# A change to a kernel

A Trainium2 kernel in raw Bass. Each change is traced through the code before it is run; then its result is given, and at the end why.

## The inputs

From the reference program:

~~~python
D_MODEL = 1024
BATCH = 1
SEQ = 256
DEPTH = 2
GRID_W = 64
CTX_LEN = 256
F_GROUPS = 4
F_GROUP_DIM = D_MODEL // 8
F_WIDTH = F_GROUPS * F_GROUP_DIM
HEAD_DIM = 64
N_HEADS = (D_MODEL // 2) // HEAD_DIM
N_KV_HEADS = N_HEADS // 4
GQ = N_HEADS // N_KV_HEADS
Q_WIDTH = N_HEADS * HEAD_DIM
KV_WIDTH = N_KV_HEADS * HEAD_DIM
KV_START = F_WIDTH + Q_WIDTH
MIX_IN = F_WIDTH + Q_WIDTH + 2 * KV_WIDTH
MIX_OUT = F_WIDTH + Q_WIDTH
Q_BLOCK = 128
ROPE_THETA = 10000.0
AXIS_ROT_DIM = HEAD_DIM // 2
ATTN_SCALE = HEAD_DIM ** -0.5
D_INNER = 2 * D_MODEL
SSM_HEAD_DIM = 64
N_SSM_HEADS = D_INNER // SSM_HEAD_DIM
N_GROUPS = 4
HEADS_PER_GROUP = N_SSM_HEADS // N_GROUPS
D_STATE = 128
D_CONV = 5
CONV_PAD = D_CONV // 2
CONV_DIM = D_INNER + 2 * N_GROUPS * D_STATE
SSM_IN = D_INNER + CONV_DIM + 2 * N_SSM_HEADS
CHUNK = 128
DT_MIN = 0.001
DT_MAX = 0.1
A_MIN = 1.0
A_MAX = 16.0
D_FF = 2816
N_EXPERTS = 8
TOP_K = 2
D_FF_EXPERT = 3584
N_EVEN = (DEPTH + 1) // 2
N_ODD = DEPTH // 2
~~~

The reference program's inputs, by name, type and shape:

~~~text
x: float32 [1, 256, 1024]
c: float32 [1, 1024]
ctx: float32 [1, 256, 1024]
c_ctx: float32 [1024]
ada_w: float32 [2, 1024, 6144]
ada_b: float32 [2, 6144]
norm_w: float32 [2, 4, 1024]
mix_in_w: float32 [1, 1024, 1280]
q_norm_w: float32 [1, 64]
k_norm_w: float32 [1, 64]
mix_out_w: float32 [1, 1024, 1024]
ffn_gu_w: float32 [1, 1024, 5632]
ffn_down_w: float32 [1, 2816, 1024]
ssm_in_w: float32 [1, 1024, 5184]
ssm_conv_w: float32 [1, 5, 3072]
ssm_conv_b: float32 [1, 3072]
ssm_dt_bias: float32 [1, 2, 32]
ssm_a_log: float32 [1, 2, 32]
ssm_d: float32 [1, 32]
ssm_norm_w: float32 [1, 2048]
ssm_out_w: float32 [1, 2048, 1024]
router_w: float32 [1, 1024, 8]
moe_gu_w: float32 [1, 8, 1024, 7168]
moe_down_w: float32 [1, 8, 3584, 1024]
~~~

## The kernel

This version passes the check below. Parts that the changes do not touch are left out, as marked.

~~~python
from contextlib import ExitStack
import numpy as np
import concourse.bass as bass
from concourse import mybir
P = 128
D_MODEL = 1024
SEQ = 256
CTX_LEN = 256
GRID_W = 64
F_GROUPS = 4
F_GROUP_DIM = D_MODEL // 8
F_WIDTH = F_GROUPS * F_GROUP_DIM
# ... lines 13 to 16 left out
MIX_IN = F_WIDTH + Q_WIDTH + 2 * N_KV * HEAD_DIM
# ... lines 18 to 30 left out
KC = D_MODEL // P
LAT, CTX = (0, 1), (2, 3)
NBLK = 4
# ... lines 34 to 36 left out
SPL = 4
UCOL = 256
ACOL = 2 * UCOL
N_ADA = 2 * 6 * D_MODEL // ACOL
ADA_FIRST = 2 * D_MODEL // ACOL
U_MIXIN = MIX_IN // UCOL
U_MIXOUT = D_MODEL // UCOL
FFN_STEPS = D_FF // UCOL
MCOL = 512
MOE_STEPS = D_FF_EXPERT // MCOL
# ... lines 47 to 49 left out
S_MIXIN = 0
S_MIXOUT = S_MIXIN + U_MIXIN
S_FFN = S_MIXOUT + U_MIXOUT
# ... lines 53 to 84 left out
def shape_constants():
# ... lines 86 to 110 left out
    first = np.concatenate([pos, ch, rope], axis=1).astype(np.float32)
    return c, first
N_FIRST = 4 * SEQ + 2 * P + 128
def build(nc, A, out):
    es = ExitStack()
    with es:
# ... lines 117 to 120 left out
        bank = [es.enter_context(nc.psum_tensor(f"bank{i}", [P, 512], F32)) for i in range(8)]
# ... lines 122 to 124 left out
        xh_t = sb("xh_t", [P, KC * 512], F32R)
        xl_t = sb("xl_t", [P, KC * 512], F32R)
# ... lines 127 to 131 left out
        ada = sb("ada", [P, 2, 48, 2])
        moda = sb("moda", [P, 4, KC, 2])
        gatec = sb("gatec", [P, 4, KC, 2])
        sc = sb("sc", [P, KC, 32])
# ... lines 136 to 141 left out
        xh = xh_t[:, :].rearrange("p (k n) -> p k n", k=KC)
        xl = xl_t[:, :].rearrange("p (k n) -> p k n", k=KC)
# ... lines 144 to 152 left out
        class Arena:
            def __init__(self, base=0, mem=ar, size=AR):
                self.at, self.mem, self.size = base, mem, size
            def take(self, n):
                a = self.mem[:, self.at:self.at + n]
                self.at += n
                assert self.at <= self.size, self.at
# ... lines 160 to 168 left out
        px = v3(m0.take(NBLK * MIX_IN), NBLK)
        first = m0.take(N_FIRST)
        dpos = v3(first[:, 0:4 * SEQ], 2)
        dch = v3(first[:, 4 * SEQ:4 * SEQ + 2 * P], 2)
        rope = first[:, 4 * SEQ + 2 * P:N_FIRST].rearrange("p (t b n) -> p t b n", t=2, b=2)
# ... lines 174 to 180 left out
        assert m1.at <= base0 + 3 * D_MODEL
        m2 = Arena(vec_at)
        qT = m2.take(NBLK * 512).rearrange("p (b c n) -> p b c n", b=NBLK, c=4)
# ... lines 184 to 186 left out
        kdup = v3(rtmp[:, 0:NBLK * 256], NBLK)
# ... lines 188 to 197 left out
        y = v3(m4.take(NBLK * D_MODEL), NBLK)
        m5 = Arena(m4.at)
        grow = [m5.take(D_MODEL) for _ in range(4)]
        sg = [m5.take(UCOL) for _ in range(2)]
        hb = [m5.take(UCOL) for _ in range(2)]
        ptmp = m5.take(D_MODEL)
        pjunk = m5.take(D_MODEL)
        assert m5.at <= AR - D_MODEL
        s0 = Arena(0)
# ... lines 207 to 224 left out
        assert sx.at == UNIT
# ... lines 226 to 242 left out
        xgh, xgl = (v3(a[:, 0:KC * P], KC) for a in (xh_t, xl_t))
# ... lines 244 to 273 left out
        lin_evac = sem("lin_evac")
# ... lines 275 to 284 left out
        dt_v, dt_e, dt_a, dt_t, dt_x = (sem(n) for n in ("dt_v", "dt_e", "dt_a", "dt_t", "dt_x"))
        pr_copy, cv_v, cv_acc, cv_out, tr_t, tr_copy, cb_t, cb_m = (
            sem(n) for n in ("pr_copy", "cv_v", "cv_acc", "cv_out", "tr_t", "tr_copy", "cb_t", "cb_m"))
        zs_done = sem("zs_done")
        xe_ready, st_t, st_v, st_done = (sem(n) for n in ("xe_ready", "st_t", "st_v", "st_done"))
        xdt_ready, bc_t, ce_exp, sg_ready, mt_exp, mt_ready, ce_ready, yy_t = (
            sem(n) for n in ("xdt_ready", "bc_t", "ce_exp", "sg_ready", "mt_exp", "mt_ready", "ce_ready", "yy_t"))
        gy_v, gy_done, gq_done, gn_t, gn_copy, gn_rms, gn_rstd, gf_v, gf_hi, gf_done = (
            sem(n) for n in ("gy_v", "gy_done", "gq_done", "gn_t", "gn_copy", "gn_rms", "gn_rstd", "gf_v", "gf_hi", "gf_done"))
        lg_t, rt_v, rt_e, rt_t, rt_done = (sem(n) for n in ("lg_t", "rt_v", "rt_e", "rt_t", "rt_done"))
        slot_ready, gat_t, gat_mod, gat_hi, gat_lo, gs_ready, gs_t, gT_ready, cmb_t, cmb_add = (
            sem(n) for n in ("slot_ready", "gat_t", "gat_mod", "gat_hi", "gat_lo", "gs_ready", "gs_t", "gT_ready", "cmb_t", "cmb_add"))
        rw_hi, rw_lo, lg_rows, lg_copy = (sem(n) for n in ("rw_hi", "rw_lo", "lg_rows", "lg_copy"))
# ... lines 298 to 307 stand in the diff
        def slot(u):
            first_u, end_u = unit_of_split(S_DT), unit_of_split(S_SSMOUT)
            if u < first_u:
                return u % RAW
            return (u - first_u) % (RAW // 2) if u < end_u else (u - end_u) % RAW
        def raw_ada(a):
            s = slot(unit_of_ada(a))
            return raw[:, s:s + 2, :].rearrange("p s n -> p (s n)").rearrange("p (t n) -> p t n", t=KC)
        def rawv(u, t):
            return raw[:, slot(u), :].rearrange("p (t n) -> p t n", t=t)
        order_ffn = swiglu_order(FFN_STEPS)
        order_moe = moe_order(MOE_STEPS)
# ... lines 320 to 325 stand in the diff
        N_MLP, N_SSM, N_MOE = 4, 8, 12
        POSTS = ([(0, b // 2, b) for b in range(4)] + [(1, b // 2, b) for b in range(4)] +
                 [(2, 0, b) for b in range(2)] + [(3, 0, b) for b in range(2)])
        GROWS = [(0, 0), (0, 1), (1, 0), (1, 1), (2, 0), (3, 0)]
        def grow_tile(r):
            return grow[r] if r < 4 else mgrow[r - 4]
        def grow_bank(r, k):
            return bank[(0 if r in (2, 3) else 4) + 2 * (r % 2) + k]
        def grow_of(n):
            return GROWS.index(POSTS[n][:2])
        def post_src(n):
            b = POSTS[n][2]
            return y[:, b, :] if n < 8 else yout[:, b, :]
        def xn_of(n):
            return mxn[n % 2] if n >= N_MOE else xn[n % 2]
        def t32_of(n):
            return (mt32, mt32b)[n % 2] if n >= N_MOE else (t32, t32b)[n % 2]
        def mod_cols(m, s):
            l, w = m // 2, m % 2
            return moda[:, m, :, s], ada[:, l, 24 * w:24 * w + KC, s]
        AT_SCALE = HEAD_DIM ** -0.5
        ITERS = [("dft", i) for i in range(8)] + [("att", i) for i in range(32)]
        def at_info(i):
            s, b, h = i // 16, i // 8, i % 8
            return s, b, h, (0, 4) if s == 0 else (2, 2)
# ... lines 351 to 357 stand in the diff
        ssd_states = [(d, k, b) for d, bs in ((0, (2, 3, 0)), (1, (3, 2, 1))) for k, b in enumerate(bs)]
        NQ = len(ssd_idx)
        NST = len(ssd_states)
        SLOTS = 10
        USED = (2, 3, 4, 5, 6, 7, 9, 10, 10, 10)
        def split_by(g, k):
            return 2 * (S_GRP + g * GROUP_UNITS) + (USED[k - 1] if k else 0) + SPL
        LIN_MIXOUT = U_MIXIN * NBLK
        LIN_SSMOUT = LIN_MIXOUT + U_MIXOUT * NBLK
        RT_N = 1
        def is_pair_unit(s):
            return S_GRP <= s < S_SSMOUT and (s - S_GRP) % GROUP_UNITS == 0
        signals = {unit_of_ada(a): 16 for a in range(N_ADA)}
# ... lines 371 to 384 left out
        def _(sp):
            sp.dma_start(vb[0:64, :], A["norm_w"].rearrange("i n (k q) -> (i n k) q", q=P)).then_inc(ld_vec, 16)
            sp.dma_start(vb[64:80, :], A["ssm_norm_w"].rearrange("i (k q) -> (i k) q", q=P)).then_inc(ld_vec, 16)
            sp.dma_start(vb[80:88, :], A["c"].rearrange("i (k q) -> (i k) q", q=P)).then_inc(ld_vec, 16)
            sp.dma_start(vb[88:96, :], A["c_ctx"].rearrange("(k q) -> k q", q=P)).then_inc(ld_vec, 16)
            sp.dma_start(con[:, :], A["const"]).then_inc(ld_con, 16)
            sp.dma_start(va[0:96, :], A["ada_b"].rearrange("l (c q) -> (l c) q", q=P)).then_inc(ld_vec, 16)
            sp.dma_start(va[96:120, :], A["ssm_conv_b"].rearrange("l (c q) -> (l c) q", q=P)).then_inc(ld_vec, 16)
            sp.dma_start(vc[0:120, :], A["ssm_conv_w"].rearrange("l t (c q) -> (l t c) q", q=P)).then_inc(ld_vec, 16)
            owner = {}
            def free(u):
                if slot(u) in owner:
                    kind, n = owner[slot(u)]
                    if kind == "ada":
# ... lines 399 to 401 left out
            def load(u, kind, n, dst, src):
                free(u)
                sp.dma_start(dst, src).then_inc(raw_landed[slot(u)], 16)
                owner[slot(u)] = (kind, n)
            def load_ada(a0, a1):
                for a in range(a0, a1):
                    l, c = divmod(a, N_ADA // 2)
                    u = unit_of_ada(a)
                    free(u + 1)
                    load(u, "ada", a, raw_ada(a), wcols(A["ada_w"][l], c * ACOL, ACOL))
                    owner[slot(u + 1)] = ("ada", a)
            def load_cols(s, w, c0, n=UCOL):
                u = unit_of_split(s)
                load(u, "split", s, rawv(u, 8)[:, :, 0:n], wcols(w, c0, n))
            load_ada(0, 1)
            sp.dma_start(xres[:, :, :], A["x"].rearrange("o (b p) n -> p (o b) n", p=P)).then_inc(ld_x, 16)
# ... lines 418 to 429 stand in the diff
            for ps in range(2):
                for i, (k, j) in enumerate(order_ffn):
                    s = S_FFN + ps * FFN_N + i
                    if k == "d":
                        u = unit_of_split(s)
                        load(u, "split", s, rawv(u, 2),
                             dn[j * UCOL:(j + 1) * UCOL, :].rearrange("(t p) n -> p t n", p=P))
                    else:
                        load_cols(s, gu, j * UCOL + (D_FF if k == "u" else 0))
            w_in = A["ssm_in_w"][0]
            x0, b0, c0 = D_INNER, 2 * D_INNER, 2 * D_INNER + N_GROUPS * D_STATE
            load_cols(S_DT, w_in, D_INNER + CONV_DIM, 2 * N_SSM_HEADS)
            for g in range(N_GROUPS):
# ... lines 443 to 446 left out
                for i in range(2):
                    load_cols(s + 1 + i, w_in, x0 + g * 512 + i * UCOL)
                for i in range(2):
                    load_cols(s + 3 + i, w_in, g * 512 + i * UCOL)
                if g == 0:
                    sp.wait_ge(xsplit_done, N_SSM + 4)
                    for dst, src in ((dbias, A["ssm_dt_bias"].rearrange("l d h -> (l d h)")),
                                     (arow, A["ssm_a_log"].rearrange("l d h -> (l d h)")),
                                     (drow, A["ssm_d"][0])):
                        sp.dma_start(dst, src.partition_broadcast(P)).then_inc(ld_ssm, 16)
            for i in range(2 * U_MIXOUT):
# ... lines 458 to 462 left out
                load_cols(S_SSMOUT + i, A["ssm_out_w"][0][kh * D_MODEL:(kh + 1) * D_MODEL, :], q * UCOL)
            sp.wait_ge(gf_done, 4)
            sp.dma_start(rw, A["router_w"][0].rearrange("(t p) n -> p t n", p=P)).then_inc(ld_rw, 16)
            def expert_weights(e, it, first):
                gu = A["moe_gu_w"][0][bass.ds(e, 1)].rearrange("o k n -> (o k) n")
                dn = A["moe_down_w"][0][bass.ds(e, 1)].rearrange("o k n -> (o k) n")
                for i, (k, j, h) in enumerate(order_moe):
                    u = U_MOE + i
                    if first and i < RAW:
# ... lines 472 to 502 left out
        def _(pool):
# ... lines 504 to 508 left out
            for g in range(N_GROUPS):
                def scaled_x(dst, blk, scale, d, done):
                    a = d * N_SSM_HEADS + g * HPG
                    pool.tensor_tensor(dst.rearrange("p (h q) -> p h q", h=HPG),
# ... lines 513 to 557 left out
        def _(pe):
            mm = pe.matmul
            def tok3(o, a_hi, a_lo, w_hi, w_lo, first, last, group=True):
                kw = {} if group else {"skip_group_check": True}
                mm(o, a_hi, w_hi, start=first, stop=False, **kw)
                mm(o, a_hi, w_lo, start=False, stop=False, **kw)
                return mm(o, a_lo, w_hi, start=False, stop=last, **kw)
# ... lines 565 to 571 left out
            def ada_a(a):
                u = unit_of_ada(a)
                pe.wait_ge(raw_landed[slot(u)], landed[u])
                if a == 0:
                    pe.wait_ge(sc_ready, 2)
                if a > 0:
                    pe.wait_ge(ada_part, a)
                w = raw_ada(a)
                for k in range(KC):
                    for g in range(4):
                        m = mm(bank[6][32 * g:32 * g + 32, 0:P], sc[:, k, :], w[:, k, g * P:(g + 1) * P],
                               start=(k == 0), stop=(k == KC - 1), tile_position=(0, 32 * g))
                m.then_inc(ada_used, 1)
            def ada_b(a):
                pe.wait_ge(ada_part, a + 1)
                if a > 0:
                    pe.wait_ge(ada_done, a)
                mm(bank[7][:, 0:8], part, sel, start=True, stop=True).then_inc(ada_col, 1)
            pe.wait_ge(vec_cols, 3)
            def norm_t(n):
                pe.wait_ge(xn_ready, n + 1)
                if n >= 2:
                    pe.wait_ge(xmod_done, n - 1)
                for k in range(KC):
# ... lines 596 to 602 stand in the diff
                        pe.wait_ge(lo_ready, p + 1)
                        for b in range(NBLK):
                            if h == 0 and u >= 2:
# ... lines 606 to 615 stand in the diff
            norm_t(0)
            norm_t(1)
            for a in range(2, ADA_FIRST):
                ada_a(a)
                ada_b(a - 1)
            ada_b(ADA_FIRST - 1)
            norm_t(2)
# ... lines 623 to 629 stand in the diff
                s, g = divmod(i, 4)
                if i >= 2:
                    pe.wait_ge(dft_t1s, i - 1)
                for b in range(2):
                    m = mm(bank[i % 2][:, :], px[:, 2 * s + b, g * P:(g + 1) * P], dpos[:, b, :],
                           start=(b == 0), stop=(b == 1))
                m.then_inc(dft_t1, 1)
            def dft_2(i):
                pe.wait_ge(dft_t1s, i + 1)
                if i >= 2:
                    pe.wait_ge(dft_lo, i - 1)
                o = bank[2 + i % 2][:, 0:SEQ]
                mm(o, dch[:, 0, :], t1s[i % 2][:, 0:SEQ], start=True, stop=False)
                mm(o, dch[:, 1, :], t1s[i % 2][:, SEQ:2 * SEQ], start=False, stop=True).then_inc(dft_out, 1)
            def qk_t_(b):
# ... lines 645 to 650 left out
                for c in range(4):
                    a = F_WIDTH + c * P
                    pe.transpose(q_[:, c * P:(c + 1) * P], px[:, b, a:a + P], ident)
# ... lines 654 to 671 left out
            def att_pv(pair):
# ... lines 673 to 676 left out
                for c in range(nk):
                    for i in pair:
                        h = at_info(i)[2]
                        r = (h % 2) * 64
                        a = F_WIDTH + Q_WIDTH + (N_KV + h // 4) * 64
                        m = mm(bank[4 + b % 2][r:r + 64, (h // 2) * P:(h // 2 + 1) * P], px[:, k0 + c, a:a + 64],
                               pts[i % 2][:, c * P:(c + 1) * P], start=(c == 0), stop=(c == nk - 1))
                        if c == nk - 1:
                            m.then_inc(at_pv, 1)
            for j in range(N_PAIRS + 1):
                if j == 4:
                    for b in range(NBLK):
                        qk_t_(b)
                    pe.wait_ge(qk_tc, 2 * NBLK)
                for k, i in pair_of(j):
# ... lines 692 to 707 stand in the diff
                    pe.wait_ge(grow_ready, r - 1)
                for k in range(KC):
                    m = mm(grow_bank(r, k // 4)[:, (k % 4) * P:(k % 4 + 1) * P],
                           gatec[:, m_, k, s:s + 1].to_broadcast((P, P)), ident, start=True, stop=True)
                m.then_inc(grow_t, 1)
            pe.wait_ge(mod_ready, 8)
            pe.wait_ge(lin_evac, LIN_SSMOUT)
            for r in range(2):
                grow_(r)
            for n in (4, 5):
                norm_t(n)
            pe.wait_ge(grow_ready, 2)
            def swiglu(s0, nblk, n, pos, xoff, c0, t0, y_free, at_step=None):
                for j in range(n + 2):
                    for kind in ("g", "u") if j < n else ():
                        for h in range(2):
                            p = 2 * (s0 + pos[(kind, j)]) + h
                            pe.wait_ge(lo_ready, p + 1)
                            for b in range(nblk):
                                c = c0 + j * nblk + b
                                if kind == "g" and h == 0 and c >= 2:
                                    pe.wait_ge(h_done, c - 1)
                                o = bank[4 + c % 2][:, 0:UCOL] if kind == "g" else bank[4 + c % 2][:, UCOL:2 * UCOL]
                                for t in range(4):
                                    k = 4 * h + t
                                    a = xoff + b * P
                                    m = tok3(o, xh[:, k, a:a + P], xl[:, k, a:a + P], *wpart(p, t, UCOL),
                                             first=(k == 0), last=(k == KC - 1))
# ... lines 736 to 748 left out
                    if j >= 2:
                        tj = t0 + j - 2
                        pe.wait_ge(ht_lo, tj + 1)
                        if j == 2 and y_free is not None:
                            pe.wait_ge(y_evac, y_free)
                        for h in range(2):
                            p = 2 * (s0 + pos[("d", j - 2)]) + h
                            pe.wait_ge(lo_ready, p + 1)
                            for b in range(nblk):
                                a = (2 * b + h) * P
                                for half in range(2):
                                    m = tok3(bank[2 * b + half][:, :], hth[:, tj % 2, a:a + P], htl[:, tj % 2, a:a + P],
                                             *wpart(p, 0, 1024, half * 512, 512),
                                             first=(j == 2 and h == 0), last=(j == n + 1 and h == 1))
# ... lines 763 to 781 left out
            for blocks, n in ((LAT, 10), (CTX, 12)):
                if blocks is CTX:
# ... lines 784 to 786 left out
                for h in range(2):
# ... lines 788 to 790 left out
                    for t in range(4):
                        k = 4 * h + t
                        m = tok3(bank[4 + blocks[0] // 2][0:64, 0:2 * P], *wpart(p, t, UCOL, 0, 64),
                                 xh[:, k, a:a + 2 * P], xl[:, k, a:a + 2 * P], first=(k == 0), last=(k == KC - 1))
                    if blocks is CTX:
                        m.then_inc(piece_used, 1)
            pe.wait_ge(dt_rows, 2)
            for b in range(NBLK):
                m = pe.transpose(bank[6][:, 64 * b:64 * b + 64], dtr[:, b * P:(b + 1) * P], ident[0:64, 0:64])
            m.then_inc(dt_cols, 1)
            def proj(g, ui, h):
# ... lines 802 to 807 left out
                for c in range(2):
                    n = 512 if ui in (1, 2) or (ui == 0 and c == 0) else SEQ
                    o = bank[c][:, 0:n]
                    for t in range(4):
                        k = 4 * h + t
                        w_hi, w_lo = wpart(p, t, UCOL, c * P, P)
                        mm(o, w_hi, xh[:, k, 0:n], start=(k == 0), stop=False)
                        mm(o, w_hi, xl[:, k, 0:n], start=False, stop=False)
                        m = mm(o, w_lo, xh[:, k, 0:n], start=False, stop=(k == KC - 1))
                m.then_inc(piece_used, 1)
            def to_tok(g, i):
# ... lines 819 to 823 left out
                for b in range(NBLK):
# ... lines 825 to 828 left out
            def decay_sums():
                pe.wait_ge(dt_a, 1)
                for b in range(NBLK):
# ... lines 832 to 863 left out
            def yy(g, q):
# ... lines 865 to 872 left out
                for i0 in (0, 2):
                    for x, y_, last in ((xdt[q // 2 % 2], mt, False), (hst[d], ce, True)):
                        for i in (i0, i0 + 1):
# ... lines 876 to 878 left out
                            m = mm(bank[6 + hq][r:r + 64, a:a + P], x[:, h * 64:h * 64 + 64],
                                   y_[q % 2][:, i * P:(i + 1) * P], start=(q < 2 and i < 2 and not last),
                                   stop=(q >= NQ - 2 and i >= 2 and last), skip_group_check=True)
                m.then_inc(yy_t, 1)
            def ssm_out(i, h):
# ... lines 884 to 887 left out
                for b in LAT:
                    for t in range(4):
                        k = 8 * kh + 4 * h + t
                        m = tok3(bank[q][:, b * UCOL:(b + 1) * UCOL], xh16[:, k, b * P:(b + 1) * P],
                                 xl16[:, k, b * P:(b + 1) * P], *wpart(p, t, UCOL),
                                 first=(k == 0 and b == 0), last=(k == 15 and b == 1), group=False)
# ... lines 894 to 972 left out
            for k in range(KC):
                m = tok3(bank[4][0:8, 0:2 * P], rwh[:, k, :], rwl[:, k, :], xh[:, k, 0:2 * P], xl[:, k, 0:2 * P],
                         first=(k == 0), last=(k == KC - 1))
# ... lines 976 to 988 left out
            def moe_swiglu(it, at_step):
                ud, cd, td = it * MOE_PIECES, C_MOE + it * MOE_STEPS, T_MOE + it * MOE_STEPS
                for j in range(MOE_STEPS + 2):
                    for kind in ("g", "u") if j < MOE_STEPS else ():
                        o = bank[4 if kind == "g" else 5][:, :]
                        for h in range(2):
                            p = 2 * pos_moe[(kind, j, h)]
                            if h == 0:
                                pe.wait_ge(sil_done if kind == "g" else h_done, cd + j)
                            for t in range(4):
# ... lines 999 to 1001 left out
                                m = tok3(o, xgh[:, k, :], xgl[:, k, :], *mpiece(p + t // 2, t % 2 * MCOL),
                                         first=(k == 0), last=(k == KC - 1))
# ... lines 1004 to 1013 left out
                    if j >= 2:
# ... lines 1015 to 1017 left out
                        for h in range(2):
                            p = 2 * pos_moe[("d", j - 2, h)]
                            for t in range(2):
                                pe.wait_ge(m_lo, ud + p + t + 1)
                                a = (2 * h + t) * P
                                for half in range(2):
                                    m = tok3(bank[half][:, :], hth[:, j % 2, a:a + P], htl[:, j % 2, a:a + P],
                                             *mpiece(p + t, half * 512),
                                             first=(j == 2 and h == 0 and t == 0),
                                             last=(j == MOE_STEPS + 1 and h == 1 and t == 1))
                                m.then_inc(m_used, 1)
            def gather(it):
                pe.wait_ge(slot_ready, it + 1)
                for k in range(KC):
# ... lines 1032 to 1044 left out
            def expert(it, before, after):
                pe.wait_ge(gat_lo, it + 1)
                def at_step(j):
# ... lines 1048 to 1056 left out
                    if j == J_GATHER and after:
# ... lines 1058 to 1085 left out
        def _(act):
            A_ = act.activation
            spl = [0]
            def hi_piece(p):
# ... lines 1090 to 1094 left out
                A_(hi[:, p % SPL, :], raw[:, slot(u), (p % 2) * PIECE:(p % 2 + 1) * PIECE], ACT.Copy
# ... lines 1096 to 1100 left out
            def hi_moe(p, it, first=False):
# ... lines 1102 to 1104 left out
                if first and p < SPL:
# ... lines 1106 to 1108 left out
                A_(hi[:, p % SPL, :], raw[:, u, (p % 2) * PIECE:(p % 2 + 1) * PIECE], ACT.Copy).then_inc(m_hi, 1)
# ... lines 1110 to 1116 left out
            A_(sc[:, :, 0], cols[:, V_C:V_C + KC], ACT.Silu).then_inc(sc_ready, 1)
            A_(sc[:, :, 1], cols[:, V_CC:V_CC + KC], ACT.Silu).then_inc(sc_ready, 1)
            def ada_copy(a):
                act.wait_ge(ada_used, a + 1)
                if a > 0:
                    act.wait_ge(ada_col, a)
                A_(part, bank[6][:, 0:P], ACT.Copy).then_inc(ada_part, 1)
# ... lines 1124 to 1135 left out
            def norm_b(n):
# ... lines 1137 to 1142 left out
                for k in range(KC):
# ... lines 1144 to 1151 left out
            ada_copy(0)
            norm_a(0)
            norm_a(1)
            ada_copy(1)
            norm_a(2)
            norm_a(3)
            for a in range(2, ADA_FIRST):
                ada_copy(a)
            for n in range(4):
                norm_b(n)
            hi_to(SPL)
            def lin_out(s0, lin0, dst):
                for u in range(U_MIXIN if s0 == S_MIXIN else U_MIXOUT):
                    hi_to(2 * (s0 + u) + 1 + SPL)
# ... lines 1166 to 1180 stand in the diff
                    act.wait_ge(dft_t1, i + 1)
                    if i >= 2:
                        act.wait_ge(dft_out, i - 1)
                    A_(t1s[i % 2], bank[i % 2][:, :], ACT.Copy).then_inc(dft_t1s, 1)
                    if i % 2 == 1:
                        b = i // 2
                        act.wait_ge(qk_ss, b + 1)
                        A_(qrms[:, b, :], qss[:, b, :], ACT.Sqrt, scale=1.0 / HEAD_DIM, bias=epsc[:, 0:1]
                           ).then_inc(qk_rms, 1)
                else:
                    nk = at_info(i)[3][1]
                    act.wait_ge(at_mx, i + 1)
# ... lines 1193 to 1196 left out
            def stage_2(k, i):
                if k == "dft":
                    s, g = divmod(i, 4)
                    act.wait_ge(dft_out, i + 1)
                    A_(xh[:, g, s * SEQ:(s + 1) * SEQ], bank[2 + i % 2][:, 0:SEQ], ACT.Copy).then_inc(dft_hi, 1)
                else:
# ... lines 1203 to 1206 left out
                    A_(pts[i % 2][:, 0:nk * P], bank[2 + i % 2][:, 0:nk * P], ACT.Copy).then_inc(at_pt, 1)
            def stage_3(k, i):
                if k == "att" and i % 8 == 7:
                    b = i // 8
                    act.wait_ge(at_pv, i + 1)
                    A_(xh[:, 4:8, b * P:(b + 1) * P], v3(bank[4 + b % 2][:, :], 4), ACT.Copy).then_inc(at_oh, 1)
            for j in range(N_PAIRS + 1):
                if j == 4:
                    for b in range(NBLK):
                        act.wait_ge(qk_t, b + 1)
                        A_(qT[:, b, :, :], qk_banks(b)[0][:, :].rearrange("p (c n) -> p c n", c=4), ACT.Copy).then_inc(qk_tc, 1)
                        A_(kT[:, :, b * P:(b + 1) * P], v3(qk_banks(b)[1][:, 0:2 * P], 2), ACT.Copy).then_inc(qk_tc, 1)
                for k, i in pair_of(j - 1):
# ... lines 1220 to 1227 stand in the diff
            lin_out(S_MIXOUT, LIN_MIXOUT, y)
            def grow_out(r):
                act.wait_ge(grow_t, r + 1)
                for k in range(2):
                    i = A_(grow_tile(r)[:, k * 512:(k + 1) * 512], grow_bank(r, k)[:, :], ACT.Copy)
                i.then_inc(grow_ready, 1)
            act.wait_ge(lin_evac, LIN_SSMOUT)
            post_a(0)
            grow_out(0)
            post_a(1)
            norm_a(4)
            norm_a(5)
# ... lines 1240 to 1246 left out
            def swiglu(s0, nblk, n, pos, c0, t0, sgt, look, at_step=None):
                for j in range(n + 2):
                    if j < n:
                        for kind in ("g", "u"):
                            for h in range(2):
                                look(2 * pos[(kind, j)] + h)
                        act.wait_ge(piece_used, 2 * (s0 + pos[("u", j)]) + 2)
                        for b in range(nblk):
# ... lines 1255 to 1257 left out
                            A_(sgt[c % 2], bank[4 + c % 2][:, 0:UCOL], ACT.Silu).then_inc(sil_done, 1)
                    if 1 <= j <= n:
# ... lines 1260 to 1263 left out
                        A_(hth[:, tj % 2, 0:2 * nblk * P], bank[6 + tj % 2][:, 0:2 * nblk * P], ACT.Copy
# ... lines 1265 to 1283 left out
            for ps in range(2):
# ... lines 1285 to 1288 left out
                for half in range(2):
                    A_(y[:, 2 * ps, half * 512:(half + 1) * 512], bank[half][:, :], ACT.Copy).then_inc(y_evac, 1)
# ... lines 1291 to 1298 left out
            for i in range(2):
                A_(dtr[:, i * 2 * P:(i + 1) * 2 * P], bank[4 + i][0:64, 0:2 * P], ACT.Copy).then_inc(dt_rows, 1)
# ... lines 1301 to 1306 left out
            def conv_in(g, i):
# ... lines 1308 to 1314 left out
                A_(cpad[n % 2][:, 0:ns, 2:2 + SEQ], v3(bank[i % 2][:, 0:ns * SEQ], ns), ACT.Copy).then_inc(pr_copy, 1)
            def conv_out(g, i):
# ... lines 1317 to 1323 left out
                dst = bT if i == 0 else cT[g % 2] if i == 1 else xs[:, g % 2::2 - g % 2, i - 2, :]
                ch = (16 + g, 20 + g, 4 * g, 4 * g + 1, 4 * g + 2, 4 * g + 3)[i]
                A_(dst, src, ACT.Silu, bias=cols[:, V_CONVB + ch:V_CONVB + ch + 1]).then_inc(cv_out, 1)
            def tok(g, i):
                act.wait_ge(tr_t, 5 * g + i + 1)
                dst = btok[g % 2][:, :, :] if i == 0 else xtok[g % 2][:, :, (i - 1) * P:i * P]
                A_(dst, v3(bank[5][:, :], NBLK), ACT.Copy).then_inc(tr_copy, 1)
# ... lines 1331 to 1338 left out
            def norm_hi(g):
                act.wait_ge(gf_v, 4 * (g + 1))
                A_(xh16[:, 4 * g:4 * g + 4, :], gy[:, 4 * g:4 * g + 4, :], ACT.Copy).then_inc(gf_hi, 1)
            def project(g, k):
# ... lines 1343 to 1371 left out
                if k == 6:
                    zs(g, 3, ACT.Copy)
# ... lines 1374 to 1408 left out
            def late(g, k):
# ... lines 1410 to 1413 left out
                if k == 2:
                    act.wait_ge(gn_t, g + 1)
                    A_(ssg[g], bank[5][:, 0:SEQ], ACT.Copy).then_inc(gn_copy, 1)
# ... lines 1417 to 1434 left out
            for q in range(U_MIXOUT):
# ... lines 1436 to 1439 left out
                A_(yout[:, :, q * UCOL:(q + 1) * UCOL], v3(bank[q][:, :], 2), ACT.Copy).then_inc(lin_evac, 1)
# ... lines 1441 to 1443 left out
            act.wait_ge(lin_evac, LIN_SSMOUT + U_MIXOUT)
# ... lines 1445 to 1455 left out
            A_(lgT[0:8, :], bank[4][0:8, 0:2 * P], ACT.Copy).then_inc(lg_copy, 1)
            act.wait_ge(rt_v, 2)
            A_(ge, gd, ACT.Exp).then_inc(rt_e, 1)
            def gather_mod(it):
                act.wait_ge(gat_t, it + 1)
                a_, b_ = mod_cols(3, 0)
                for k in range(KC):
# ... lines 1463 to 1465 left out
            def expert(it, first, after):
                def look(key):
                    for p in range(2 * pos_moe[key] + SPL, 2 * pos_moe[key] + SPL + 2):
                        if p < MOE_PIECES or after:
                            hi_moe(p, it)
                ud, cd, td = it * MOE_PIECES, C_MOE + it * MOE_STEPS, T_MOE + it * MOE_STEPS
                for j in range(MOE_STEPS + 2):
# ... lines 1473 to 1480 left out
                    if 1 <= j <= MOE_STEPS:
# ... lines 1482 to 1484 left out
                        A_(hth[:, (j - 1) % 2, :], bank[6 + (j - 1) % 2][:, :], ACT.Copy).then_inc(ht_hi, 1)
                    if j == 3:
                        act.wait_ge(gs_t, it + 1)
                        A_(gT[:, :, :], v3(bank[2][:, 0:2 * P], 2), ACT.Copy).then_inc(gT_ready, 1)
                    if j == J_GATHER and after:
# ... lines 1490 to 1494 left out
                A_(yexp[:, 0:512], bank[0][:, :], ACT.Copy).then_inc(y_evac, 1)
# ... lines 1496 to 1522 left out
        def _(dve):
# ... lines 1524 to 1528 left out
            def lo_to(n):
                while spl[0] < min(n, P_MOE):
                    p = spl[0]
                    dve.wait_ge(hi_ready, p + 1)
                    lo_sub(p, slot(unit_of_split(p // 2)), p % 2, lo_ready)
                    spl[0] += 1
# ... lines 1535 to 1545 left out
            def ada_take(a):
                l, c = divmod(a, N_ADA // 2)
                dve.wait_ge(ada_col, a + 1)
                TT(ada[:, l, 4 * c:4 * c + 4, :], v3(bank[7][:, 0:8], 4),
                   cols[:, V_ADAB + l * 48 + 4 * c:V_ADAB + l * 48 + 4 * c + 4].unsqueeze(2).to_broadcast((P, 4, 2)),
                   ALU.add).then_inc(ada_done, 1)
            def norm_w(l, i):
                a = V_NORM + (l * 4 + i) * KC
                return cols[:, a:a + KC].unsqueeze(2).to_broadcast((P, KC, 2))
            def scale_cols(m):
                l, w = divmod(m, 2)
                STT(moda[:, m, :, :], ada[:, l, 24 * w + KC:24 * w + 2 * KC, :], 1.0, norm_w(l, 2 * w),
                    ALU.add, ALU.mult).then_inc(mod_ready, 1)
            def gate_cols(m):
                l, w = divmod(m, 2)
                TT(gatec[:, m, :, :], ada[:, l, 24 * w + 2 * KC:24 * w + 3 * KC, :], norm_w(l, 2 * w + 1), ALU.mult
# ... lines 1562 to 1567 left out
            def norm_b(n):
                b = NORMS[n][2]
                dve.wait_ge(xmod_done, n + 1)
                dve.tensor_copy(xh[:, :, b * P:(b + 1) * P], v3(t32_of(n), KC)).then_inc(xsplit_hi, 1)
                dve.wait_ge(xsplit_hi, n + 1)
                TT(xl[:, :, b * P:(b + 1) * P], v3(t32_of(n), KC), xh[:, :, b * P:(b + 1) * P].bitcast(F32), ALU.subtract
# ... lines 1574 to 1582 left out
                    ).then_inc(po_t, 1)
                dve.wait_ge(po_t, n + 1)
                TT(xblk[b], xblk[b], t, ALU.add).then_inc(po_done, 1)
            ada_take(0)
            norm_a(0)
            norm_a(1)
            ada_take(1)
            norm_a(2)
            norm_a(3)
            for a in range(2, ADA_FIRST):
                ada_take(a)
            dve.wait_ge(ada_done, ADA_FIRST)
            scale_cols(0)
# ... lines 1596 to 1603 stand in the diff
            def heads(b, n0=0, n1=10):
                a = F_WIDTH
                return px[:, b, a + n0 * 64:a + n1 * 64].rearrange("p (h n) -> p h n", n=64)
            def qk_1(b):
                own(TT(qsq, px[:, b, F_WIDTH:F_WIDTH + 640], px[:, b, F_WIDTH:F_WIDTH + 640], ALU.mult))
                dve.tensor_reduce(qss[:, b, :], qsq.rearrange("p (h n) -> p h n", n=64), AX.X, ALU.add
                                  ).then_inc(qk_ss, 1)
            def qk_2(b):
                dve.wait_ge(qk_rms, b + 1)
                own(dve.reciprocal(qrs[:, b, :], qrms[:, b, :]))
                own(TT(heads(b), heads(b), qrs[:, b, :].unsqueeze(2).to_broadcast((P, 10, 64)), ALU.mult))
                TT(heads(b, 0, 8), heads(b, 0, 8), qkw[:, 0:1, :].to_broadcast((P, 8, 64)), ALU.mult)
                own(TT(heads(b, 8, 10), heads(b, 8, 10), qkw[:, 1:2, :].to_broadcast((P, 2, 64)), ALU.mult))
            def qk_3(b):
                if b in LAT:
                    x = px[:, b, F_WIDTH:F_WIDTH + 640].rearrange("p (h n two) -> p h n two", n=32, two=2)
# ... lines 1620 to 1628 left out
            def qk_4(b):
                a = F_WIDTH + Q_WIDTH
                dve.tensor_copy(kdup[:, b, :].rearrange("p (v two n) -> p v two n", v=2, two=2),
                                px[:, b, a:a + 2 * 64].rearrange("p (v n) -> p v n", v=2).unsqueeze(2)
# ... lines 1633 to 1646 left out
            def stage_2(k, i):
                if k == "dft":
                    s, g = divmod(i, 4)
                    dve.wait_ge(dft_hi, i + 1)
                    TT(xl[:, g, s * SEQ:(s + 1) * SEQ], bank[2 + i % 2][:, 0:SEQ],
                       xh[:, g, s * SEQ:(s + 1) * SEQ].bitcast(F32), ALU.subtract).then_inc(dft_lo, 1)
# ... lines 1653 to 1658 left out
                       ).then_inc(at_nrm, 1)
            def stage_3(k, i):
                if k == "att" and i % 8 == 7:
                    b = i // 8
                    dve.wait_ge(at_oh, b + 1)
                    TT(xl[:, 4:8, b * P:(b + 1) * P], v3(bank[4 + b % 2][:, :], 4),
                       xh[:, 4:8, b * P:(b + 1) * P].bitcast(F32), ALU.subtract).then_inc(at_ol, 1)
            for j in range(N_PAIRS + 1):
                if j == 4:
                    for b in range(NBLK):
                        qk_4(b)
                for k, i in pair_of(j - 1):
# ... lines 1671 to 1678 stand in the diff
            dve.wait_ge(ada_done, N_ADA)
            for m in range(1, 4):
                scale_cols(m)
            for m in range(4):
                gate_cols(m)
            for u in range(U_MIXOUT):
                lo_to(2 * (S_MIXOUT + u) + 2 + SPL)
            post(0)
            post(1)
            norm_a(4)
            norm_a(5)
            post(2)
# ... lines 1691 to 1695 left out
            def swiglu(s0, nblk, n, pos, c0, t0, sgt, ht, look, at_step=None):
                for j in range(n + 2):
                    if j < n:
                        for kind in ("g", "u"):
                            for h in range(2):
                                look(2 * pos[(kind, j)] + h)
                        for b in range(nblk):
# ... lines 1703 to 1707 left out
                            TT(ht[c % 2], sgt[c % 2], bank[4 + c % 2][:, UCOL:2 * UCOL], ALU.mult).then_inc(h_done, 1)
# ... lines 1709 to 1728 left out
            for ps in range(2):
                s0 = S_FFN + ps * FFN_N
                swiglu(s0, 2, FFN_STEPS, pos_ffn, ps * 2 * FFN_STEPS, ps * FFN_STEPS, sg, hb,
                       lambda i, s0=s0: lo_to(2 * s0 + i + 1 + SPL), lambda j, ps=ps: mlp_side(ps, j))
# ... lines 1733 to 1741 left out
            for h in range(2):
                lo_to(2 * S_DT + h + 1 + SPL)
            dve.wait_ge(ld_ssm, 48)
            dve.wait_ge(dt_cols, 1)
            TT(v3(st1, NBLK), v3(bank[6][:, 0:256], NBLK), dbias.unsqueeze(1).to_broadcast((P, NBLK, 64)), ALU.add
# ... lines 1747 to 1764 left out
            STT(dta[:, :, :], dt_[:, :, :], -1.0, arow.unsqueeze(1).to_broadcast((P, NBLK, 64)), ALU.mult, ALU.mult
# ... lines 1766 to 1794 left out
            def project(g, k):
                if g == N_GROUPS:
                    if 6 <= k <= 7:
                        lo_to(2 * S_SSMOUT + k - 5 + SPL)
# ... lines 1799 to 1807 left out
                lo_to(split_by(g, k))
# ... lines 1809 to 1891 left out
            lo_to(2 * S_SSMOUT + 4 + SPL)
            norm_ab(3)
            lo_to(2 * S_SSMOUT + 6 + SPL)
            norm_lo(3)
            for i in range(6, 16):
                lo_to(2 * S_SSMOUT + i + 1 + SPL)
# ... lines 1898 to 1940 left out
            def gather_split(it):
                dve.wait_ge(gat_mod, it + 1)
                dve.tensor_copy(xgh, v3(mt32, KC)).then_inc(gat_hi, 1)
                dve.wait_ge(gat_hi, it + 1)
                TT(xgl, v3(mt32, KC), xgh.bitcast(F32), ALU.subtract).then_inc(gat_lo, 1)
# ... lines 1946 to 1952 left out
            def expert(e, it, before, after):
                def look(key):
                    for p in range(2 * pos_moe[key] + SPL, 2 * pos_moe[key] + SPL + 2):
                        if p < MOE_PIECES or after:
                            lo_moe(p, it)
                ud, cd, td = it * MOE_PIECES, C_MOE + it * MOE_STEPS, T_MOE + it * MOE_STEPS
                for j in range(MOE_STEPS + 2):
# ... lines 1960 to 1978 left out
                    if j == J_SLOTS and after:
                        slots(e + 1, it + 1, posm)
                    if j == MOE_STEPS and after:
# ... lines 1982 to 2022 left out
_INS = ["x", "c", "ctx", "c_ctx", "ada_w", "ada_b", "norm_w", "mix_in_w", "q_norm_w", "k_norm_w", "mix_out_w",
        "ffn_gu_w", "ffn_down_w", "ssm_in_w", "ssm_conv_w", "ssm_conv_b", "ssm_dt_bias", "ssm_a_log", "ssm_d",
        "ssm_norm_w", "ssm_out_w", "router_w", "moe_gu_w", "moe_down_w"]
def kernel(**inputs):
# ... lines 2027 to 2031 left out
    const, first = shape_constants()
    arrays, aps = {}, {}
    for name in _INS + ["const", "first"]:
        a = _np.ascontiguousarray({"const": const, "first": first}[name] if name in ("const", "first") else inputs[name])
        arrays[f"in_{name}_dram"] = a
        aps[name] = nc.dram_tensor(f"in_{name}_dram", a.shape, _mybir.dt.from_np(a.dtype), kind="ExternalInput").ap()
    out = nc.dram_tensor("out_0_dram", (1, SEQ, D_MODEL), F32, kind="ExternalOutput").ap()
# ... lines 2039 to 2041 left out
~~~

## The check

Each version is built for the chip and then run in the instruction-level simulator with its race detector on. The run must end, and the outputs must be finite and agree with the reference within bounds. A version can fail by a data race, a semaphore race, a deadlock, NaN or inf, wrong values, a read of memory that it has not written, or a refusal by the build. The simulator fills memory that was never written with NaN and refuses most reads of bytes that still belong to an earlier tile.

## Change 1, to the kernel above

~~~diff
--- before.py
+++ after.py
@@ -298,10 +298,17 @@
         stored = sem("stored")
         vstep, astep = sem("vstep"), sem("astep")
         ssg = [st1, st2, st3, sc[:, :, :].rearrange("p k n -> p (k n)")]
+        early = ([("ada", a) for a in range(ADA_FIRST)] + [("mix", 0), ("mix", 1), ("ada", 4), ("ada", 5), ("mix", 2),
+                 ("mix", 3), ("ada", 6), ("ada", 7), ("mix", 4), ("pad", 0)] +
+                 [("ada", a) for a in range(8, N_ADA)])
+        early_at, n_early = {}, 0
+        for key in early:
+            early_at[key] = n_early
+            n_early += 2 if key[0] == "ada" else 1
         def unit_of_split(s):
-            return 2 * ADA_FIRST + s if s < S_MIXOUT else s + 2 * N_ADA + U_MIXIN % 2
+            return early_at[("mix", s)] if s < S_MIXOUT else s - S_MIXOUT + n_early
         def unit_of_ada(a):
-            return 2 * a if a < ADA_FIRST else 2 * a + U_MIXIN + U_MIXIN % 2
+            return early_at[("ada", a)]
         U_MOE = unit_of_split(S_MOE)
         def wcols(w, c0, n):
             return w.rearrange("(t p) n -> p t n", p=P)[:, :, c0:c0 + n]
@@ -320,6 +327,8 @@
         def pos_of(order):
             return {k: i for i, k in enumerate(order)}
         pos_ffn, pos_moe = pos_of(order_ffn), pos_of(order_moe)
+        def lin_bank(u, b):
+            return bank[2 * (u % 2) + b // 2][:, (b % 2) * UCOL:(b % 2 + 1) * UCOL]
         xblk = [xres[:, 0, :], xres[:, 1, :], xctx[:, 0, :], xctx[:, 1, :]]
         NORMS = ([(0, b // 2, b) for b in range(4)] + [(1, b // 2, b) for b in range(4)] +
                  [(2, b // 2, b) for b in range(4)] + [(3, 0, b) for b in range(2)])
@@ -351,7 +360,10 @@
         def qk_banks(b):
             return (bank[0], bank[1]) if b % 2 else (bank[4], bank[5])
         N_PAIRS = len(ITERS) // 2
-        assert N_PAIRS == N_ADA - ADA_FIRST
+        N_DFT_PAIRS = 4
+        ADA_ATT = N_ADA - (N_PAIRS - N_DFT_PAIRS)
+        def ada_of(j):
+            return ADA_ATT + j - N_DFT_PAIRS if N_DFT_PAIRS <= j < N_PAIRS else None
         def pair_of(j):
             return ITERS[2 * j:2 * j + 2] if 0 <= j < N_PAIRS else []
         ssd_idx = [(d, b, q) for d, bs in ((0, (0, 1)), (1, (1, 0))) for b in bs for q in range(2)]
@@ -418,12 +430,15 @@
             load_ada(1, 2)
             sp.dma_start(xctx, A["ctx"].rearrange("o (b p) n -> p (o b) n", p=P)).then_inc(ld_ctx, 16)
             load_ada(2, ADA_FIRST)
-            for i in range(U_MIXIN):
-                load_cols(S_MIXIN + i, A["mix_in_w"][0], i * UCOL)
+            for kind, n in early[ADA_FIRST:early.index(("pad", 0))]:
+                if kind == "ada":
+                    load_ada(n, n + 1)
+                else:
+                    load_cols(S_MIXIN + n, A["mix_in_w"][0], n * UCOL)
             sp.dma_start(first, A["first"]).then_inc(ld_first, 16)
             sp.dma_start(qkw[:, 0, :], A["q_norm_w"][0].partition_broadcast(P)).then_inc(ld_qkw, 16)
             sp.dma_start(qkw[:, 1, :], A["k_norm_w"][0].partition_broadcast(P)).then_inc(ld_qkw, 16)
-            load_ada(ADA_FIRST, N_ADA)
+            load_ada(ADA_ATT, N_ADA)
             for i in range(U_MIXOUT):
                 load_cols(S_MIXOUT + i, A["mix_out_w"][0], i * UCOL)
             gu, dn = A["ffn_gu_w"][0], A["ffn_down_w"][0]
@@ -596,7 +611,7 @@
                     m = pe.transpose(bank[2 * (n % 2) + k // 4][:, (k % 4) * P:(k % 4 + 1) * P],
                                      xn_of(n)[:, k * P:(k + 1) * P], ident)
                 m.then_inc(xt_done, 1)
-            def linear(s0, lin0):
+            def linear(s0, lin0, after):
                 for u in range(U_MIXIN if s0 == S_MIXIN else U_MIXOUT):
                     for h in range(2):
                         p = 2 * (s0 + u) + h
@@ -606,10 +621,11 @@
                                 pe.wait_ge(lin_evac, lin0 + (u - 2) * NBLK + b + 1)
                             for t in range(4):
                                 k = 4 * h + t
-                                m = tok3(bank[(u % 2) * 4 + b][:, 0:UCOL], xh[:, k, b * P:(b + 1) * P],
+                                m = tok3(lin_bank(u, b), xh[:, k, b * P:(b + 1) * P],
                                          xl[:, k, b * P:(b + 1) * P], *wpart(p, t, UCOL),
-                                         first=(k == 0), last=(k == KC - 1))
+                                         first=(k == 0), last=(k == KC - 1), group=False)
                         m.then_inc(piece_used, 1)
+                        after(2 * u + h)
             ada_a(0)
             ada_a(1)
             ada_b(0)
@@ -623,7 +639,22 @@
             norm_t(3)
             pe.wait_ge(xsplit_done, 4)
             pe.wait_ge(ada_done, ADA_FIRST)
-            linear(S_MIXIN, 0)
+            def ada_side(q):
+                if q == 3:
+                    ada_a(4)
+                if q == 4:
+                    ada_b(4)
+                    ada_a(5)
+                if q == 6:
+                    ada_b(5)
+                if q == 7:
+                    ada_a(6)
+                if q == 8:
+                    ada_b(6)
+                    ada_a(7)
+                if q == 9:
+                    ada_b(7)
+            linear(S_MIXIN, 0, ada_side)
             pe.wait_ge(ld_first, 16)
             pe.wait_ge(lin_evac, LIN_MIXOUT)
             def dft_1(i):
@@ -692,16 +723,16 @@
                     (dft_1 if k == "dft" else att_s)(i)
                 for k, i in pair_of(j - 1):
                     (dft_2 if k == "dft" else att_t)(i)
-                if j >= 1:
-                    ada_b(ADA_FIRST + j - 1)
-                if j < N_PAIRS:
-                    ada_a(ADA_FIRST + j)
+                if ada_of(j - 1) is not None:
+                    ada_b(ada_of(j - 1))
+                if ada_of(j) is not None:
+                    ada_a(ada_of(j))
                 if ("att" in [k for k, _ in pair_of(j - 1)]):
                     att_pv([i for _, i in pair_of(j - 1)])
             pe.wait_ge(at_ol, 4)
             pe.wait_ge(dft_lo, 8)
             pe.wait_ge(ada_done, N_ADA)
-            linear(S_MIXOUT, LIN_MIXOUT)
+            linear(S_MIXOUT, LIN_MIXOUT, lambda q: None)
             def grow_(r):
                 m_, s = GROWS[r]
                 if r >= 4:
@@ -1166,15 +1197,17 @@
                     hi_to(2 * (s0 + u) + 2 + SPL)
                     act.wait_ge(piece_used, 2 * (s0 + u) + 2)
                     for b in range(NBLK):
-                        A_(dst[:, b, u * UCOL:(u + 1) * UCOL], bank[(u % 2) * 4 + b][:, 0:UCOL], ACT.Copy
-                           ).then_inc(lin_evac, 1)
+                        A_(dst[:, b, u * UCOL:(u + 1) * UCOL], lin_bank(u, b), ACT.Copy).then_inc(lin_evac, 1)
             def lin_in():
                 for u in range(U_MIXIN):
                     hi_to(min(2 * u + 2 + SPL, 2 * S_MIXOUT))
+                    if u in (2, 4):
+                        ada_copy(u + 3)
                     act.wait_ge(piece_used, 2 * u + 2)
                     for b in range(NBLK):
-                        A_(px[:, b, u * UCOL:(u + 1) * UCOL], bank[(u % 2) * 4 + b][:, 0:UCOL], ACT.Copy
-                           ).then_inc(lin_evac, 1)
+                        A_(px[:, b, u * UCOL:(u + 1) * UCOL], lin_bank(u, b), ACT.Copy).then_inc(lin_evac, 1)
+                    if u in (1, 3):
+                        ada_copy(u + 3)
             lin_in()
             def stage_1(k, i):
                 if k == "dft":
@@ -1220,8 +1253,8 @@
                     stage_2(k, i)
                 for k, i in pair_of(j):
                     stage_1(k, i)
-                if j < N_PAIRS:
-                    ada_copy(ADA_FIRST + j)
+                if ada_of(j) is not None:
+                    ada_copy(ada_of(j))
                 for k, i in pair_of(j - 1):
                     stage_3(k, i)
             hi_to(2 * S_MIXOUT + SPL)
@@ -1596,8 +1629,11 @@
             for n in range(4):
                 norm_b(n)
             lo_to(SPL)
-            for u in range(U_MIXIN):
-                lo_to(min(2 * u + 2 + SPL, 2 * S_MIXOUT))
+            lo_to(9)
+            ada_take(4)
+            lo_to(2 * S_MIXOUT)
+            for a in range(5, 8):
+                ada_take(a)
             dve.wait_ge(lin_evac, LIN_MIXOUT)
             dve.wait_ge(ld_qkw, 32)
             dve.wait_ge(ld_first, 16)
@@ -1671,8 +1707,8 @@
                     stage_2(k, i)
                 for k, i in pair_of(j):
                     stage_1(k, i)
-                if j >= 1:
-                    ada_take(ADA_FIRST + j - 1)
+                if ada_of(j - 1) is not None:
+                    ada_take(ada_of(j - 1))
                 for k, i in pair_of(j - 1):
                     stage_3(k, i)
             lo_to(2 * S_MIXOUT + SPL)
~~~

### Trace

1. Diff, hunk by hunk.
 - `early`, `early_at`, `n_early`: new unit numbers for the ada and mix-in weights, hence new slots of `raw`.
 - `lin_bank(u, b)`: two 256-column blocks per PSUM bank, banks 0-3.
 - `N_DFT_PAIRS`, `ADA_ATT`, `ada_of`: which pair iteration carries which ada chunk.
 - sp: mix-in and ada 4-7 loads interleaved, then `load_ada(ADA_ATT, N_ADA)`.
 - PE `linear`: new argument `after`, output `lin_bank(u, b)`, `group=False`; the waits and `first`/`last` stay.
 - PE `ada_side`: ada 4-7 inside mix-in; banks 6, 7, `ada_used`, `ada_col`.
 - PE pair loop: `ada_of`; mix-out gets an empty `after`.
 - ACT `lin_out`, `lin_in`: read `lin_bank`, with `ada_copy` 4-7 placed in the loop.
 - ACT and DVE pair loops: `ada_of`. DVE mix-in: `lo_to(9)`, `ada_take(4)`, the remaining pieces, takes 5-7.

2. Constants. `MIX_IN` = 512 + 512 + 256 = 1280, so `U_MIXIN` = 5. `N_ADA` = 24, `ADA_FIRST` = 4, `N_PAIRS` = 20, `ADA_ATT` = 24 - 16 = 8. Does the numbering stay consistent? ada0-3 are units 0-7, mix0/1 are 8/9, ada4 10, ada5 12, mix2/3 14/15, ada6 16, ada7 18, mix4 20, pad 21, ada8 22, up to `n_early` = 22 + 32 = 54. The old first unit after mix-in was 5 + 48 + 1 = 54, so later units are unmoved. Every ada starts on an even unit, as before, so `raw[:, s:s + 2, :]` keeps its parity. The loads are issued in increasing unit order. `RAW` and the filling of `landed` are left out; nothing printed contradicts the new order.

3. Does each ada chunk run once on all engines? PE does 0-3, then 4-7 in `ada_side`, then 8 at j = 4 through 23 at j = 19, with `ada_b(23)` at j = 20. ACT copies 4 (u=1), 5 (u=2), 6 (u=3), 7 (u=4), then 8-23. DVE takes 4, then 5-7, then `ada_of(j - 1)` from j = 5. All 24 are covered, and `pe.wait_ge(ada_done, N_ADA)` is met.

4. Can the interleaving deadlock? Taking pieces 2u+h:
 - After q = 3, `ada_a(4)` needs `ada_part` 4, already there. ACT evacuates u=1 and does `ada_copy(4)`, giving `ada_part` 5.
 - At q = 4 PE has signalled `piece_used` 5 before calling `after`; `ada_b(4)` needs `ada_part` 5 and `ada_done` 4; then `ada_a(5)` runs.
 - ACT at u=2 does `hi_to(10)`, then `ada_copy(5)`, needing `ada_used` 6 and `ada_col` 5, both from q = 4. If mix4's load must wait for an early ada slot such as ada5's, that release also comes from q = 4, which needs only pieces through 4.
 - q = 6: `ada_b(5)` needs `ada_part` 6 and `ada_done` 5. DVE reaches `ada_take(4)` after piece 8, whose high part ACT makes in `hi_to(10)`. Closed.
 - q = 7 to 9: `ada_a(6)`, copy 6 after evacuation u=3, `ada_b(6)` with `ada_done` 6 from take 5, `ada_a(7)`, copy 7 before evacuation u=4, `ada_b(7)` with `ada_done` 7. No cycle in the printed waits.

5. Are banks 6 and 7 free during mix-in? The old linear used `(u % 2) * 4 + b`, all eight banks. The new one uses 0-3. `norm_t` also writes banks 0-3, but `pe.wait_ge(xsplit_done, 4)` stands before the linear. ada holds 6 and 7 alone until the DFT, which starts on banks 0-3 after `lin_evac` reaches `LIN_MIXOUT`. Closed.

6. The shared banks: is accumulation intact? For u = 0, blocks 0 and 1 are bank 0, columns 0:256 and 256:512; blocks 2 and 3 are bank 1. The nest is h outside, b, then t inside, with `first=(k == 0)`, k = 4h + t.
 - h=0, b=0: k=0 has `start=True`; k=1..3 add. Columns 0:256 hold the partial sum over k = 0..3, bits set.
 - h=0, b=1: k=0 has `start=True` again, in the same bank and all four quadrants. The Trainium skill's PSUM page says such a first matmul clears the written bits of the whole 2 KiB bank on the quadrants it writes, and keeps the data. Block 0's bits are now clear.
 - h=1, b=0: k=4, `start=False`. Bits clear, so the first product overwrites the partial sum. The second finds the bit set and adds.
 Block 0 ends with only k = 4..7. Block 1 keeps its bits, since no start follows it in that bank before it finishes, and is correct.

7. Does anything rescue block 0? `group=False` passes `skip_group_check=True`, which silences a check and leaves `start` as written. `ssm_out`, which also shares a bank, uses `first=(k == 0 and b == 0 ...)`; this linear has no such condition. Blocks 0 and 2 lose half the contraction for every u, in mix-in and again in mix-out. Block 0 is a latent block, whose `px` feeds the DFT and attention and then `xres`, which becomes the output. The values are finite: the overwrite is with real products.

8. Are PE writes ordered against ACT reads in the shared bank? For u = 2, b = 0 PE waits `lin_evac` >= 1, meaning u=0 block 0 was copied; ACT may still be copying block 1 from columns 256:512 of bank 0. `lo_ready` 5 does not order it either, because ACT makes piece 4 before evacuating u=0. The bytes differ, but it is one bank and all quadrants. The Trainium skill says two engines on one bank and quadrant at once collide, whatever the address. So a bank conflict is open, and ACT's `hi_to(6)` before the evacuation makes the overlap plausible. Whether it occurs, or is reported for disjoint bytes, depends on timing and on the detector.

9. Weighing. The cleared bits are certain on every schedule, since they follow from PE's own program order. The bank conflict of step 8 is a possible earlier stop. No deadlock, bounds or build fault was found. The forecast is a run that ends with finite but wrong outputs, blocks 0 and 2 having lost k = 0..3 in both linears; the bank conflict is the second candidate.

Verdict before the run: it gives wrong values (chance of passing: 3 in 100).

### Result

The version failed with a data race.

~~~text
PsumBankConflict: PSUM bank conflict (core 0): PE WRITE(bank0) and the earlier Activation READ(bank0) both use PSUM bank 0, partitions 0-31, and nothing orders them: the earlier instruction is Activation instruction #54 and engine PE is only synchronized with Activation instructions through #53.
Prior Instruction I-12393 : ACT Activation out=[dt.float32@ar_set+6400:[[18400, 128], [1, 256]]] in=[dt.float32@bank0_set+256:[[512, 128], [1, 256]], 0, 1, 0] func=ActivationFunctionType.Copy  update:S[lin_evac]++1
Current Instruction I-1775 :  PE Matmult wait:S[lin_evac]>=1 out=[dt.float32@bank0_set:[[512, 128], [1, 256]]] in=[dt.float32r@hi_set:[[4096, 128], [1, 256]], dt.float32r@xh_t_set:[[4096, 128], [1, 128]]] start_tensor_calc=True stop_tensor_calc=False tile_size=(128, 128) tile_position=(0, 0) 
~~~

## Trying a fix

Step 8 found it: `lin_evac>=1` orders PE's `bank0` write only behind Activation #53; #54 reads `bank0+256`, block 1 of the pair. The wait must cover both copies of a bank. Step 6's cleared bits need one `start` per bank, as in `ssm_out`; both linears share these lines.

~~~diff
--- before.py
+++ after.py
@@ -619,10 +619,10 @@
                         for b in range(NBLK):
                             if h == 0 and u >= 2:
-                                pe.wait_ge(lin_evac, lin0 + (u - 2) * NBLK + b + 1)
+                                pe.wait_ge(lin_evac, lin0 + (u - 2) * NBLK + 2 * (b // 2) + 2)
                             for t in range(4):
                                 k = 4 * h + t
                                 m = tok3(lin_bank(u, b), xh[:, k, b * P:(b + 1) * P],
                                          xl[:, k, b * P:(b + 1) * P], *wpart(p, t, UCOL),
-                                         first=(k == 0), last=(k == KC - 1), group=False)
+                                         first=(k == 0 and b % 2 == 0), last=(k == KC - 1 and b % 2 == 1), group=False)
                         m.then_inc(piece_used, 1)
                         after(2 * u + h)
~~~

The waits become 2, 2, 4, 4 beyond the base, so both readers of each bank finish first. They never exceed the old block 3 count, and no new wait cycle appears. The even block's start clears the bank; the odd block's first product then overwrites, and later products add in both. The left-out slot bookkeeping and the interleaved ada loads remain the main risk, because the run stopped early. Chance of passing: 88 in 100.

The patched version passed the check.

The pass confirms that the two lines together satisfy the check; neither was tested alone, and the patched version was not run on a chip. The patch cures both faults: the wait now covers both copies of a bank, and one start per bank keeps the sums. It gives up only the conflicting overlap within a bank; the interleaved ada work stays. Both linears use these lines, so no further place shows.

## Why change 1 failed

The Trainium skill's PSUM page counts a conflict per bank and quadrant, so disjoint columns do not help; on a chip the two accesses raise an error and spoil data if they overlap in time. Before change 1 each block of a unit had its own bank, so the per-block wait sufficed, and so did a start for every block.

The second fault follows from the same page's zero region: the odd block's start clears the even block's written bits. With only the even block starting, the odd block's first product finds its bits clear and overwrites, and both blocks accumulate after that.

The trace in hindsight. The forecast was wrong in its order, not in its sight of the fault. Step 8 found the pair, then left it open: "Whether it occurs, or is reported for disjoint bytes, depends on timing and on the detector." Step 9 ranked it below the lost sums of step 6.

Two things printed decided it. The check runs with a race detector, which asks whether anything orders the two accesses, and the PSUM rule goes by bank and quadrant. The missing order is therefore certain on every schedule, and it stops the run at u = 2 of the first linear, before any output is compared.

Steps 6 and 7 stand by the skill's zero-region rule, and the patched version changes those flags; no run shows the wrong values alone.

To carry over. When a change packs two blocks into one PSUM bank, recount every reuse wait by bank and quadrant rather than by block. Where the blocks' accumulations in one bank and quadrant are open at once, check that no later block's first matmul has a start that clears bits another block still needs. A missing order that the race detector can see is met before wrong values are compared.
